# A change to a kernel

A Trainium2 kernel in raw Bass. Each change is traced through the code before it is run; then its result is given, and at the end why.

## The inputs

From the reference program:

~~~python
D_MODEL = 1024
BATCH = 1
SEQ = 512
DEPTH = 2
D_MIX = D_MODEL
D_FF = 4 * D_MODEL
NORM_EPS = 1e-5
SHORT_CONV = 4
ATT_HEAD_DIM = 64
ATT_Q_HEADS = (D_MIX // 2) // ATT_HEAD_DIM
ATT_KV_HEADS = ATT_Q_HEADS // 4
ATT_WINDOW = 128
ROPE_THETA = 500000.0
ROPE_DIM = ATT_HEAD_DIM // 4
ML_HEADS = 4
ML_V_DIM = (D_MIX // 2) // ML_HEADS
ML_QK_DIM = ML_V_DIM // 2
ML_CHUNK = 128
ML_NORM_EPS = 1e-6
SSM_HEAD_DIM = 64
SSM_HEADS = (D_MIX // 2) // SSM_HEAD_DIM
SSM_GROUPS = 2
SSM_STATE = 128
SSM_CHUNK = 128
RW_HEAD_DIM = 64
RW_HEADS = (D_MIX // 2) // RW_HEAD_DIM
RW_DECAY_LORA = 64
RW_AAA_LORA = 64
RW_GATE_LORA = 128
RW_LN_EPS = 64e-5
N_EVEN = (DEPTH + 1) // 2
N_ODD = DEPTH // 2
ATT_Q_W = ATT_Q_HEADS * ATT_HEAD_DIM
ATT_KV_W = ATT_KV_HEADS * ATT_HEAD_DIM
ML_QK_W = ML_HEADS * ML_QK_DIM
ML_V_W = ML_HEADS * ML_V_DIM
EVEN_IN = ATT_Q_W + 2 * ATT_KV_W + 2 * ML_QK_W + 2 * ML_V_W + 2 * ML_HEADS
EVEN_OUT = ATT_Q_W + ML_V_W
SSM_INNER = SSM_HEADS * SSM_HEAD_DIM
~~~

The reference program's inputs, by name, type and shape:

~~~text
x: float32 [1, 512, 1024]
mix_norm: float32 [2, 1024]
mlp_norm: float32 [2, 1024]
w_up: float32 [2, 1024, 4096]
w_down: float32 [2, 4096, 1024]
e_w_in: float32 [1, 1024, 2312]
e_w_out: float32 [1, 1024, 1024]
att_sinks: float32 [1, 8]
ml_conv_w: float32 [1, 4, 512]
ml_conv_b: float32 [1, 512]
ml_i_bias: float32 [1, 4]
ml_f_bias: float32 [1, 4]
ml_norm: float32 [1, 512]
o_w_in: float32 [1, 1024, 3336]
o_w_out: float32 [1, 1024, 1024]
ssm_conv_w: float32 [1, 4, 1024]
ssm_conv_b: float32 [1, 1024]
ssm_dt_bias: float32 [1, 8]
ssm_a_log: float32 [1, 8]
ssm_d: float32 [1, 8]
ssm_norm: float32 [1, 512]
rw_mu: float32 [1, 1792]
rw_w0: float32 [1, 512]
rw_w2: float32 [1, 64, 512]
rw_a0: float32 [1, 512]
rw_a2: float32 [1, 64, 512]
rw_g2: float32 [1, 128, 512]
rw_k_k: float32 [1, 512]
rw_k_a: float32 [1, 512]
rw_r_k: float32 [1, 8, 64]
rw_ln_w: float32 [1, 512]
rw_ln_b: float32 [1, 512]
final_norm: float32 [1024]
~~~

## The kernel

This version passes the check below. Parts that the changes do not touch are left out, as marked.

~~~python
from contextlib import ExitStack
import numpy as np
import concourse.bass as bass
from concourse import mybir
F32 = mybir.dt.float32
F32R = mybir.dt.float32r
ALU = mybir.AluOpType
ACT = mybir.ActivationFunctionType
AX = mybir.AxisListType
P = 128
T = 512
NT = T // P
D = 1024
KT = D // P
FF = 4096
SW = P
RING = 4
CUT = 2
NBANK = 8
BANK = 512
NEG = -1.0e30
HUGE = 1.0e38
DECAY_K = float(np.exp(np.float32(-0.5)))
SUB = 32
HALF = P // 2
# ... lines 26 to 28 left out
    half = 8
# ... lines 30 to 45 left out
    first = np.where((k > _row) & (k <= _row + P) & (k >= P), 0.0, NEG)
# ... lines 47 to 67 left out
def _offsets(cols):
    at, out = 0, {}
    for name, a in cols:
        out[name] = (at, a.shape[1])
        at += a.shape[1]
    return out, at
MAIN_COLS, EVEN_COLS = _const_columns()
MAIN_AT, MAIN_W = _offsets(MAIN_COLS)
EVEN_AT, EVEN_W = _offsets(EVEN_COLS)
STACK_A = [("mix_norm", 16), ("mlp_norm", 16), ("final_norm", 8), ("ml_conv_w", 16), ("ml_conv_b", 4),
           ("ssm_conv_w", 32), ("ssm_conv_b", 8)]
STACK_B = [("rw_mu", 14), ("rw_w0", 4), ("rw_a0", 4), ("rw_k_k", 4), ("rw_k_a", 4), ("rw_r_k", 4)]
ROWS = [("att_sinks", 8), ("ml_i_bias", 4), ("ml_f_bias", 4), ("ssm_dt_bias", 8), ("ssm_a_log", 8), ("ssm_d", 8),
        ("ml_norm", 512), ("ssm_norm", 512), ("rw_ln_w", 512), ("rw_ln_b", 512)]
def _starts(spec):
    at, out = 0, {}
    for name, n in spec:
        out[name] = at
        at += n
    return out, at
A_AT, A_N = _starts(STACK_A)
B_AT, B_N = _starts(STACK_B)
R_AT, R_N = _starts(ROWS)
E_GATES, E_Q, E_K, E_VA, E_QK, E_V, E_O = 2304, 0, 512, 640, 768, 1280, 1792
GATE_SLOT = E_GATES + 8 - P
EVEN_SLOTS = ([(GATE_SLOT, ("f", "gates"))] + [(E_QK + P * j, ("qk", j)) for j in range(4)]
              + [(E_K, ("k",)), (E_VA, ("f", "v_att"))] + [(E_Q + P * j, ("q", j)) for j in range(4)]
              + [(E_V + P * j, ("f", "v", j)) for j in range(4)] + [(E_O + P * j, ("f", "o", j)) for j in range(4)])
O_Z, O_XBC, O_DT, O_RW = 0, 512, 1536, 1544
RW_ORDER = [12, 13] + list(range(4, 8)) + list(range(4)) + list(range(8, 12))
ODD_SLOTS = ([(O_DT, ("f", "dt"))] + [(O_XBC + P * j, ("xbc", j)) for j in range(8)]
# ... lines 99 to 145 left out
    after = {14: ("ssd_front", 0), 16: ("ssd_back", 0), 17: ("ssd_front", 1), 19: ("ssd_back", 1),
             20: ("ssd_front", 2), 22: ("ssd_back", 2), 23: ("ssd_front", 3), 25: ("ssd_back", 3)}
# ... lines 148 to 159 left out
def rwkv_chunks():
    def heads(n, first, last):
        for hh in range(first, last):
            yield "mats", n, hh // 2, hh % 2
# ... lines 164 to 167 left out
        for half in range(2):
            yield "pt", n, 0, half
        for half in range(2):
            yield "d", n, half
            yield "dt_", n, 0, half
        for half in range(2):
            yield "pt", n, 1, half
        for half in range(2):
# ... lines 176 to 189 left out
SCALED_TILES = [key[1:] for _, key in ODD_SLOTS if key[0] == "f"]
STAGE_AT = 13056
ARENA = STAGE_AT + 2 * P
class Plan:
    def __init__(self):
        self.turns = [0] * NBANK
        self.at = {}
        self.next = 0
    def put(self, *key, bank=None, times=1):
        if bank is None:
            bank = self.next
            self.next = (self.next + 1) % NBANK
        assert key not in self.at, key
        self.at[key] = (bank, self.turns[bank])
        self.turns[bank] += times
def make_plan():
    plan = Plan()
    put = plan.put
    for k in range(KT):
        put("x", k)
    for layer in range(2):
# ... lines 211 to 248 left out
        else:
# ... lines 250 to 282 left out
                put("g_tok", n)
            inv_bank = plan.at["kk_inv", 0][0]
            for f in range(4):
                for par in range(2):
                    put("sub", f, par, bank=(inv_bank + par + (2 if f == 3 else 0)) % NBANK)
                if f == 0:
                    for n in range(NT):
                        put("rv_tok", n, bank=plan.at["g_tok", n][0])
            put("bonus")
            for item in rwkv_chunks():
                put(*item)
            for f in range(4):
                put("y_rw", f)
        for j in range(KT):
            put("out", layer, j, bank=j)
        put("norm", 2 * layer + 1, bank=NBANK - 1)
        for j in range(8):
            put("mlp", layer, j, bank=j, times=8)
    put("norm", 4)
    for t in range(NT):
        for half in range(2):
            put("result", t, half)
    return plan
def trunk(nc, dram, out):
    PLAN = make_plan()
    with ExitStack() as ctx:
        def sb(name, width):
            return ctx.enter_context(nc.sbuf_tensor(name, [P, width], F32))
        def sem(name):
            return ctx.enter_context(nc.semaphore(name))
        def cut(tile, at, *shape):
            n = int(np.prod(shape))
            v = tile[:, at:at + n]
            if len(shape) == 2:
                v = v.rearrange("p (a b) -> p a b", b=shape[1])
            if len(shape) == 3:
                v = v.rearrange("p (a b c) -> p a b c", b=shape[1], c=shape[2])
            return v
        ps = ctx.enter_context(nc.psum_tensor("ps", [P, NBANK, BANK], F32))
        h_t = sb("h", KT * T)
        y_t = sb("y_mix", KT * T)
        raw_w = sb("raw_w", RING * KT * SW)[:, :].rearrange("p (r k c) -> p r k c", r=RING, c=SW)
        def sbr(stack, name, width):
            return stack.enter_context(nc.sbuf_tensor(name, [P, width], F32R))
# ... lines 327 to 332 left out
        rwkv_raw = sb("rwkv_raw", 14 * (T + 1))
        with ExitStack() as inner:
            hn_hi = sbr(inner, "hn_hi", KT * T)[:, :].rearrange("p (k t) -> p k t", t=T)
            hn_lo = sbr(inner, "hn_lo", KT * T)[:, :].rearrange("p (k t) -> p k t", t=T)
        late = sb("late", 2 * KT * T)
        with ExitStack() as inner:
            hid_hi = sbr(inner, "hid_hi", KT * T)[:, :].rearrange("p (k t) -> p k t", t=T)
            hid_lo = sbr(inner, "hid_lo", KT * T)[:, :].rearrange("p (k t) -> p k t", t=T)
        arena = sb("arena", ARENA)
        rms_t = sb("rms", T)[:, :]
        relu_t = sb("relu", 2 * T)[:, :].rearrange("p (a t) -> p a t", a=2)
        lora = sb("lora", 512 * 2)
        h = cut(h_t, 0, KT, T)
        y_mix = cut(y_t, 0, KT, T)
        def const(name):
            at, w = MAIN_AT[name]
            return main_t[:, at:at + w]
        ident, ones, upper, blocks = const("ident"), const("ones"), const("upper"), const("blocks")
        eps = const("eps")
        def col_a(name, i):
            return cols_t[:, A_AT[name] + i:A_AT[name] + i + 1]
        def col_b(name, i):
            return cols_t[:, A_N + B_AT[name] + i:A_N + B_AT[name] + i + 1]
        def row(name, width):
            return rows_t[:, R_AT[name]:R_AT[name] + width]
        def over(ap, axis, n):
            v = ap.unsqueeze(axis)
            shape = list(v.shape)
            shape[axis] = n
            return v.to_broadcast(shape)
        def h8(ap):
            return ap.rearrange("p (c d) -> p c d", d=64)
        bank_full = [sem(f"bank_full{b}") for b in range(NBANK)]
        bank_free = [sem(f"bank_free{b}") for b in range(NBANK)]
# ... lines 367 to 376 left out
        out_done = sem("out_done")
# ... lines 378 to 380 left out
        squared = sem("squared")
        rms_root = sem("rms_root")
        normed = sem("normed")
        summed = sem("summed")
        scaled = sem("scaled")
        high = sem("high")
        hid_square, hid_high, hid_ready = sem("hid_square"), sem("hid_high"), sem("hid_ready")
        def bank(key):
            return ps[:, PLAN.at[key][0], :]
        def free(eng, *key):
            b, turn = PLAN.at[key]
            if turn:
                eng.wait_ge(bank_free[b], turn)
            return ps[:, b, :]
        def full(eng, *key):
            b, turn = PLAN.at[key]
            eng.wait_ge(bank_full[b], turn + 1)
            return ps[:, b, :]
        def drained(eng, *key):
            b, turn = PLAN.at[key]
            eng.wait_ge(bank_free[b], turn + 1)
        def full_sem(*key):
            return bank_full[PLAN.at[key][0]]
        def free_sem(*key):
            return bank_free[PLAN.at[key][0]]
        base = {}
        n_slots = 0
        for layer in range(2):
# ... lines 409 to 415 left out
        for layer in range(2):
# ... lines 417 to 424 left out
        def take(*shape):
            at = pos[0]
            pos[0] += int(np.prod(shape))
            assert pos[0] <= STAGE_AT, pos[0]
            return cut(arena, at, *shape)
        even_t = take(EVEN_W)
        def even_const(name):
            at, w = EVEN_AT[name]
            return even_t[:, at:at + w]
# ... lines 434 to 458 left out
        def tiny(*shape):
            at = sm_at[0]
            sm_at[0] += int(np.prod(shape))
            assert sm_at[0] <= 640
            return cut(small, at, *shape)
        a_mx, a_nm, a_se, a_rs, a_es, a_l = (tiny(3, 4) for _ in range(6))
        fg, af, lf, li, gg, gmax, cmx, mx, marr, mm, dfa, dfb, wi_arg, em_arg = (tiny(NT, 4) for _ in range(14))
# ... lines 466 to 525 left out
        names = ("att_max att_exp att_probs halo rope_done v_ones conv_ready silu_done soft_e soft_l lf_ready "
                 "g_diag m_diag m_ready wl_ready mexp k_scaled qkw_ready c_ready n_keep hm_done ln_root o_sig "
                 "y_ml_ready ssm_conv ssm_silu s_soft_e s_soft_l da_ready acum_args acum_exps s_diag s_masked "
                 "s_decay s_m_ready xdt_ready s_new s_yprod z_silu s_root y_ssm_ready mixed tanh_done gd_sig "
                 "cum_args cum_exps kk_sq rk_ready scales tilde s_rw_ready ln2_var ln2_root y_rw_ready x_out "
                 "kkraw inv_zero inv_filled omka_ready f_scaled x_out_right root_inverted sub_turned k_gained "
                 "kk_inverted tilde_kr o_gained y_ml_gated affine_made ml_normed affine_step").split()
        S = {n: sem(n) for n in names}
        block = ctx.enter_context(nc.Block())
        @block.sync
        def _(sp):
            sp.dma_start(x_tok_in, dram["x"][0].rearrange("(n p) d -> p n d", p=P)).then_inc(x_in, 16)
            sp.dma_start(main_t[:, 0:2 * P], dram["main_const"][:, 0:2 * P]).then_inc(ident_in, 16)
            def load(n, src):
                if n >= RING:
                    sp.wait_ge(w_cut, n - RING + 1)
                sp.dma_start(raw_w[:, n % RING], src).then_inc(w_full[n % RING], 16)
            for layer in range(2):
                for j, (c0, _) in enumerate(EVEN_SLOTS if layer == 0 else ODD_SLOTS):
                    load(base["in", layer] + j, w_in[layer][:, c0:c0 + SW].rearrange("(k p) c -> p k c", p=P))
                for j in range(KT):
                    load(base["out", layer] + j,
                         w_out[layer][:, j * SW:(j + 1) * SW].rearrange("(k p) c -> p k c", p=P))
                up = dram["w_up"][layer].rearrange("(k p) c -> p k c", p=P)
                down = dram["w_down"][layer].rearrange("(k p) c -> p k c", p=P)
                b0 = base["mlp", layer]
                with sp.Fori(0, 4) as i:
                    for s in range(16):
                        sp.wait_ge(w_cut, i * 16 + (b0 + s - RING + 1))
                        src = (up[:, :, bass.ds(i * (KT * SW) + s * SW, SW)] if s < 8 else
                               down[:, bass.ds(i * KT, KT), (s - 8) * SW:(s - 7) * SW])
                        sp.dma_start(raw_w[:, (b0 + s) % RING], src).then_inc(w_full[(b0 + s) % RING], 16)
            for t in range(NT):
                sp.wait_ge(S["x_out"], t + 1)
                sp.wait_ge(S["x_out_right"], t + 1)
                sp.dma_start(out[0, t * P:(t + 1) * P, :], arena[:, t * D:(t + 1) * D]).then_inc(out_done, 16)
            sp.wait_ge(out_done, 16 * NT)
        @block.gpsimd
        def _(pool):
            n_stack = 0
            nc.gpsimd.memset(arena[:, STAGE_AT:STAGE_AT + 2 * P], 0.0).then_inc(stack_zero, 1)
            pool.wait_ge(stack_zero, 1)
            for tile, spec, at in ((arena[:, STAGE_AT:STAGE_AT + P], STACK_A, A_AT),
                                   (arena[:, STAGE_AT + P:STAGE_AT + 2 * P], STACK_B, B_AT)):
                for name, n in spec:
                    a = dram[name]
                    axes = " ".join("abcd"[:len(a.shape)])
                    flat = a.rearrange(axes + " -> (" + axes + ")") if len(a.shape) > 1 else a
                    pool.dma_start(tile[at[name]:at[name] + n, :], flat.rearrange("(n p) -> n p", p=P)
                                   ).then_inc(stack_in, 16)
                    n_stack += 1
            pool.dma_start(main_t[:, 2 * P:], dram["main_const"][:, 2 * P:]).then_inc(main_in, 16)
            pool.dma_start(even_t, dram["even_const"]).then_inc(even_in, 16)
            for name, n in ROWS:
                pool.dma_start(row(name, n), dram[name][0:1, :].to_broadcast([P, n])).then_inc(rows_in, 16)
# ... lines 581 to 583 left out
            def low_part(n):
                nc.gpsimd.tensor_tensor(w_lo[:, n % CUT], raw_w[:, n % RING], w_hi[:, n % CUT].bitcast(F32), ALU.subtract
                                        ).then_inc(w_cut, 1)
            for layer in range(2):
                for n in range(base["in", layer], base["mlp", layer]):
                    pool.wait_ge(w_high, n + 1)
                    low_part(n)
# ... lines 591 to 631 left out
        N_STACK = len(STACK_A) + len(STACK_B)
        stage_a, stage_b = arena[:, STAGE_AT:STAGE_AT + P], arena[:, STAGE_AT + P:STAGE_AT + 2 * P]
        @block.tensor
        def _(pe):
            mm = nc.tensor.matmul
            def close(ins, *key):
                ins.then_inc(full_sem(*key), 1)
            def turn(key, parts):
                o = free(pe, *key)
                for j, src in enumerate(parts):
                    ins = nc.tensor.transpose(o[:, j * P:(j + 1) * P], src, ident)
                close(ins, *key)
            def norm(i):
                o = free(pe, "norm", i)
                pe.wait_ge(summed, KT * (i + 1))
                close(mm(o, ones, rms_t, start=True, stop=True), "norm", i)
            def products(pairs):
                for k in range(KT):
                    o, (a_hi, a_lo), (b_hi, b_lo) = pairs(k)
                    mm(o, a_hi, b_hi, start=(k == 0), stop=False)
                    mm(o, a_hi, b_lo, start=False, stop=False)
                    ins = mm(o, a_lo, b_hi, start=False, stop=(k == KT - 1))
                return ins
            def feature_tile(o, slot, hi, lo, before=None):
                def pairs(k):
                    if before:
                        before(k)
                    return o, (w_hi[:, slot, k, :], w_lo[:, slot, k, :]), (hi[:, k, :], lo[:, k, :])
                return products(pairs)
            def operand_ready(phase):
                return lambda k: pe.wait_ge(normed, KT * phase + k + 1)
            def project_in(layer, j):
                n = base["in", layer] + j
                key = (EVEN_SLOTS if layer == 0 else ODD_SLOTS)[j][1]
                pe.wait_ge(w_cut, n + 1)
                close(feature_tile(free(pe, *key), n % CUT, hn_hi, hn_lo,
                                   before=operand_ready(3 * layer) if j == 0 else None), *key)
            def turn_projected(layer, key, buf):
                if layer == 0:
                    drained(pe, "f", *key)
                else:
                    pe.wait_ge(S["f_scaled"], SCALED_TILES.index(key) + 1)
                turn(key, [f_tile[layer][:, buf, t * P:(t + 1) * P] for t in range(NT)])
            def project_out(layer):
                for j in range(KT):
                    n = base["out", layer] + j
                    pe.wait_ge(w_cut, n + 1)
                    close(feature_tile(free(pe, "out", layer, j), n % CUT, hid_hi, hid_lo,
                                       before=operand_ready(3 * layer + 1) if j == 0 else None), "out", layer, j)
            def mlp(layer):
                b0 = base["mlp", layer]
                def pass_of(i, first):
                    for s in range(16):
                        n = b0 + s
                        b, t0 = PLAN.at["mlp", layer, s % 8]
                        pe.wait_ge(w_cut, i * 16 + (n + 1))
                        pe.wait_ge(bank_free[b], i * 2 + (t0 + s // 8))
                        if s < 8:
                            ins = feature_tile(ps[:, b, :], n % CUT, hn_hi, hn_lo,
                                               before=operand_ready(3 * layer + 2) if first and s == 0 else None)
                        else:
                            ins = feature_tile(ps[:, b, :], n % CUT, hid_hi, hid_lo, before=(
                                lambda k: pe.wait_ge(hid_ready, i * 8 + (32 * layer + k + 1))) if s == 8 else None)
                        ins.then_inc(bank_full[b], 1)
                        if first and s == 0:
                            norm(2 * layer + 1)
                pass_of(0, True)
                with pe.Fori(1, 4) as i:
                    pass_of(i, False)
            def even():
                dup = even_const("dup").rearrange("p (g m) -> p g m", g=2)
                turned = 0
                for item in even_front():
                    kind, u = item[0], item[1]
                    n, g = (u // 2, u % 2) if kind in ("score", "att_out") else (None, None)
                    if kind == "slot":
                        project_in(0, u)
                    elif kind == "turn":
                        turn_projected(0, u, turned % 2)
                        turned += 1
                    elif kind == "rope":
                        drained(pe, *(("q", u) if u < 4 else ("k",)))
                        pe.wait_ge(even_in, 16)
                        close(mm(free(pe, "rope", u), even_const("rot"), qk_raw[:, u, :], start=True, stop=True),
                              "rope", u)
                    elif kind == "dup":
                        pe.wait_ge(S["rope_done"], 1)
                        close(mm(free(pe, "dup", u), dup[:, u, :], k_rot, start=True, stop=True), "dup", u)
# ... lines 720 to 797 left out
            def odd():
# ... lines 799 to 898 left out
                for item in rwkv_chunks():
# ... lines 900 to 979 left out
                    elif kind == "y":
                        drained(pe, "u", n)
                        o = free(pe, "y", n)
                        for f in range(4):
                            c = slice(f * P, (f + 1) * P)
                            if n:
                                mm(o[:, c], raw[:, f, rtok], s_rw[:, n % 2, c], start=True, stop=True,
                                   skip_group_check=True)
                            for par in range(2):
                                hh = 2 * f + par
                                c = slice(hh * 64, hh * 64 + 64)
                                mm(o[:, c], mats[:, hh, 2, :], v_tok[:, n, c], start=(n == 0), stop=True,
                                   skip_group_check=True)
                                ins = mm(o[:, c], mats[:, hh, 3, :], neg_u[:, c], start=False, stop=True,
                                         skip_group_check=True)
                        close(ins, "y", n)
                    else:
# ... lines 997 to 999 left out
                        for f in range(4):
                            c = slice(f * P, (f + 1) * P)
                            mm(o[:, c], k_tok[:, n % 2, c], v_tok[:, n, c], start=True, stop=False)
                            ins = mm(o[:, c], bb_tok[:, n % 2, c], neg_u[:, c], start=False, stop=True)
                        close(ins, "s_rw", n)
                pe.wait_ge(S["y_rw_ready"], NT)
                for f in range(4):
                    turn(("y_rw", f), [y_rw[:, n, f * P:(f + 1) * P] for n in range(NT)])
            pe.wait_ge(ident_in, 16)
            pe.wait_ge(x_in, 16)
            for k in range(KT):
                turn(("x", k), [x_tok_in[:, n, k * P:(k + 1) * P] for n in range(NT)])
            for layer in range(2):
                if layer == 0:
                    norm(0)
                    pe.wait_ge(stack_in, 16 * N_STACK)
                    for key, tile in (("stack_a", stage_a), ("stack_b", stage_b)):
                        close(nc.tensor.transpose(free(pe, key)[:, 0:P], tile, ident), key)
                    pe.wait_ge(main_in, 16)
                (even if layer == 0 else odd)()
                project_out(layer)
                mlp(layer)
            pe.wait_ge(summed, KT * 5)
            o = free(pe, "norm", 4)
            for t in range(NT):
                ins = mm(o[:, t:t + 1], rms_t[:, t * P:(t + 1) * P], ones[:, 0:1], start=True, stop=True)
            close(ins, "norm", 4)
            pe.wait_ge(normed, KT * 7)
            for t in range(NT):
                for half in range(2):
                    turn(("result", t, half), [y_mix[:, 4 * half + j, t * P:(t + 1) * P] for j in range(4)])
        @block.scalar
        def _(act):
            steps = [0]
            A = nc.scalar.activation
            def link(ins):
                steps[0] += 1
                ins.then_inc(act_step, 1)
                act.wait_ge(act_step, steps[0])
            def drain(dst, *key, src=None, scale=1.0):
                o = full(act, *key)
                A(dst, o if src is None else src, ACT.Copy, scale=scale).then_inc(free_sem(*key), 1)
            next_slot = [0]
            def high_part(n):
                A(w_hi[:, n % CUT], raw_w[:, n % RING], ACT.Copy).then_inc(w_high, 1)
            def cut_next():
                n = next_slot[0]
                if n == n_slots:
                    return
                next_slot[0] += 1
                act.wait_ge(w_full[n % RING], 16 * (n // RING + 1))
                if n >= CUT:
                    b, turn = slot_use[n - CUT]
                    act.wait_ge(bank_full[b], turn + 1)
                    act.wait_ge(w_cut, n - CUT + 1)
                high_part(n)
            def square(i, k):
                n = KT * i + k
                if k >= 2:
                    act.wait_ge(summed, n - 1)
                A(relu_t[:, k % 2, :], h[:, k, :], ACT.Square).then_inc(squared, 1)
            def norm(i):
                o = full(act, "norm", i)
                A(rms_t, o, ACT.Sqrt, scale=1.0 / D, bias=eps[:, 0:1]).then_inc(free_sem("norm", i), 1)
            def cut_normed():
                for k in range(KT):
                    act.wait_ge(scaled, k + 1)
                    A(hn_hi[:, k, :], relu_t[:, k % 2, :], ACT.Copy).then_inc(high, 1)
            def cut_mixed(turned):
                for k in range(4):
                    A(hid_hi[:, k, :], y_mix[:, k, :], ACT.Copy).then_inc(high, 1)
                for f in range(4):
                    drain(y_mix[:, 4 + f, :], turned, f)
                for f in range(4):
                    drained(act, turned, f)
                    A(hid_hi[:, 4 + f, :], y_mix[:, 4 + f, :], ACT.Copy).then_inc(high, 1)
            def high_gained(gain, j):
                k = j % KT
                A(hn_hi[:, k, :], h[:, k, :], ACT.Copy, scale=col_a(gain, j)).then_inc(high, 1)
            def project_out(layer):
                for k in range(KT):
                    if k < KT - 1:
                        cut_next()
                    drained(act, "out", layer, k)
                    high_gained("mlp_norm", 8 * layer + k)
                    if k == KT - 1:
                        cut_next()
                    square(2 * layer + 1, k)
            def mlp(layer):
                def hidden(i, j):
                    b, t0 = PLAN.at["mlp", layer, j]
                    act.wait_ge(bank_free[b], i * 2 + (t0 + 1))
                    A(relu_t[:, j % 2, :], relu_t[:, j % 2, :], ACT.Square).then_inc(hid_square, 1)
                    act.wait_ge(hid_square, i * 8 + (32 * layer + j + 1))
                    A(hid_hi[:, j, :], relu_t[:, j % 2, :], ACT.Copy).then_inc(hid_high, 1)
                b0 = base["mlp", layer]
                assert next_slot[0] == b0 + CUT
                def pass_of(i, first):
                    for s in range(16):
                        n = b0 + s + CUT
                        b, t0 = PLAN.at["mlp", layer, s % 8]
                        act.wait_ge(w_full[n % RING], i * (16 * 16 // RING) + 16 * (n // RING + 1))
                        act.wait_ge(bank_full[b], i * 2 + (t0 + s // 8 + 1))
                        act.wait_ge(w_cut, i * 16 + (n - CUT + 1))
                        high_part(n)
                        if first and s == 0:
                            norm(2 * layer + 1)
                        if s < 8:
                            hidden(i, s)
                pass_of(0, True)
                with act.Fori(1, 3) as i:
                    pass_of(i, False)
                next_slot[0] += 48
                for s in range(16):
                    if s < 15:
                        cut_next()
                    if s < 8:
                        hidden(3, s)
                    else:
                        b, t0 = PLAN.at["mlp", layer, s - 8]
                        act.wait_ge(bank_free[b], t0 + 8)
                        if layer == 0:
                            high_gained("mix_norm", 8 + s - 8)
                        if s == 15:
                            cut_next()
                        square(2 * layer + 2, s - 8)
# ... lines 1126 to 1138 left out
            def column_block(tile, j):
                return tile[:, :, j * P:(j + 1) * P]
            turned = 0
            f_count = 0
            def drain_feature(layer, key, buf):
                drain(f_tile[layer][:, buf, :], *key)
# ... lines 1145 to 1210 left out
            def ml_root(n):
                act.wait_ge(S["hm_done"], n + 1)
                A(mv[:, 4 * n:4 * n + 4, 1], mv[:, 4 * n:4 * n + 4, 1], ACT.Sqrt, bias=eps[:, 1:2]).then_inc(S["ln_root"], 1)
# ... lines 1214 to 1226 left out
            def ssm_squares(n):
                act.wait_ge(S["z_silu"], n + 1)
                for g in range(2):
                    link(A(z_tok[:, n, g * 256:(g + 1) * 256], s_y[:, n, g * 256:(g + 1) * 256], ACT.Square,
                           accum_out=gss[:, 2 * n + g:2 * n + g + 1]))
# ... lines 1232 to 1294 left out
            o = full(act, "kk_sum")
            A(rms_t[0:8, :], o[0:8, :], ACT.Sqrt).then_inc(free_sem("kk_sum"), 1)
            def ln_root(n):
                act.wait_ge(S["ln2_var"], n + 1)
                A(lnv[:, n, :], lnv[:, n, :], ACT.Sqrt, scale=1.0 / 64, bias=eps[:, 2:3]).then_inc(S["ln2_root"], 1)
            def sub_blocks(f, par):
                o = full(act, "sub", f, par).rearrange("p (n s) -> p n s", n=NT)
                for q in range(P // SUB):
                    rows = slice(q * SUB, (q + 1) * SUB)
                    ins = A(sub_tok[rows, :, 2 * f + par::8].rearrange("p s n -> p n s"), o[rows, :, rows], ACT.Copy,
                            scale=-1.0)
                ins.then_inc(free_sem("sub", f, par), 1)
# ... lines 1307 to 1339 left out
            def turned(n):
                if n >= 2:
                    full(act, "s_rw", n - 2)
                drain(k_tok[:, n % 2, :], "rk_tok", n)
                drain(bb_tok[:, n % 2, :], "rb_tok", n)
            def fill_inverses(n):
                for i, (src, dst) in enumerate(((inv_cols, inv_t), (inv_rows, inv_d))):
                    act.wait_ge(S["inv_zero"], 2 * n + i + 1)
                    for q in range(P // SUB):
                        rows = slice(q * SUB, (q + 1) * SUB)
                        ins = A(dst[rows, :, rows], src[rows, :, n * 8:n * 8 + 8].rearrange("p c j -> p j c"), ACT.Copy)
                    ins.then_inc(S["inv_filled"], 1)
# ... lines 1352 to 1378 left out
            o = full(act, "norm", 4)
            A(token_root, o[:, 0:NT], ACT.Sqrt, scale=1.0 / D, bias=eps[:, 0:1]).then_inc(free_sem("norm", 4), 1)
            act.wait_ge(S["root_inverted"], 1)
            for t in range(NT):
                o = full(act, "result", t, 0)
                A(arena[:, t * D:t * D + 512], o, ACT.Copy, scale=token_root[:, t:t + 1]).then_inc(S["x_out"], 1)
        @block.vector
        def _(dve):
            steps = [0]
            V = nc.vector
            def link(ins):
                steps[0] += 1
                ins.then_inc(dve_step, 1)
                dve.wait_ge(dve_step, steps[0])
            def sum_squares(i, k):
                n = KT * i + k
                dve.wait_ge(squared, n + 1)
                if k:
                    dve.wait_ge(summed, n)
                    V.tensor_tensor(rms_t, rms_t, relu_t[:, k % 2, :], ALU.add).then_inc(summed, 1)
                else:
                    V.tensor_copy(rms_t, relu_t[:, k % 2, :]).then_inc(summed, 1)
            def norm(i):
                drained(dve, "norm", i)
                link(V.reciprocal(rms_t, rms_t))
                if i == 0:
                    drained(dve, "stack_a")
                    drained(dve, "stack_b")
                    dve.wait_ge(main_in, 16)
                if i:
                    return
                for k in range(KT):
                    if k >= 2:
                        low(i, k - 2)
                    V.scalar_tensor_tensor(out=relu_t[:, k % 2, :], in0=h[:, k, :], scalar=col_a("mix_norm", k),
                                           in1=rms_t, op0=ALU.mult, op1=ALU.mult
                                           ).then_inc(scaled, 1)
                low(i, KT - 2)
                low(i, KT - 1)
            def low(i, k):
                phase = [0, 2, 3, 5][i]
                dve.wait_ge(high, KT * phase + k + 1)
                V.tensor_tensor(hn_lo[:, k, :], relu_t[:, k % 2, :], hn_hi[:, k, :].bitcast(F32), ALU.subtract
                                ).then_inc(normed, 1)
                dve.wait_ge(normed, KT * phase + k + 1)
            def low_mixed(layer):
                if layer == 1:
                    for f in range(4):
                        full(dve, "y_rw", f)
                for k in range(KT):
                    dve.wait_ge(high, KT * (3 * layer + 1) + k + 1)
                    V.tensor_tensor(hid_lo[:, k, :], y_mix[:, k, :], hid_hi[:, k, :].bitcast(F32), ALU.subtract
                                    ).then_inc(normed, 1)
            def low_gained(phase, gain, j):
                k = j % KT
                dve.wait_ge(high, KT * phase + k + 1)
                V.scalar_tensor_tensor(out=hn_lo[:, k, :], in0=h[:, k, :], scalar=col_a(gain, j),
                                       in1=hn_hi[:, k, :].bitcast(F32), op0=ALU.mult, op1=ALU.subtract
                                       ).then_inc(normed, 1)
            def project_out(layer):
                low_mixed(layer)
                for k in range(KT):
                    o = full(dve, "out", layer, k)
                    V.tensor_tensor(h[:, k, :], h[:, k, :], o, ALU.add).then_inc(free_sem("out", layer, k), 1)
                    low_gained(3 * layer + 2, "mlp_norm", 8 * layer + k)
                    sum_squares(2 * layer + 1, k)
            def mlp(layer):
                def hidden(i):
                    for j in range(8):
                        b, t0 = PLAN.at["mlp", layer, j]
                        dve.wait_ge(bank_full[b], i * 2 + (t0 + 1))
                        V.scalar_tensor_tensor(out=relu_t[:, j % 2, :], in0=ps[:, b, :], scalar=0.0, in1=rms_t,
                                               op0=ALU.max, op1=ALU.mult).then_inc(bank_free[b], 1)
                        dve.wait_ge(hid_high, i * 8 + (32 * layer + j + 1))
                        V.tensor_tensor(hid_lo[:, j, :], relu_t[:, j % 2, :], hid_hi[:, j, :].bitcast(F32), ALU.subtract
                                        ).then_inc(hid_ready, 1)
                        dve.wait_ge(hid_ready, i * 8 + (32 * layer + j + 1))
                def add(i, j):
                    b, t0 = PLAN.at["mlp", layer, j]
                    dve.wait_ge(bank_full[b], i * 2 + (t0 + 2))
                    V.tensor_tensor(h[:, j, :], h[:, j, :], ps[:, b, :], ALU.add).then_inc(bank_free[b], 1)
                dve.wait_ge(summed, KT * (2 * layer + 2))
                def final(j):
                    if layer == 0:
                        low_gained(3, "mix_norm", 8 + j)
                        sum_squares(2, j)
                    else:
                        sum_squares(4, j)
                        V.tensor_scalar(y_mix[:, j, :], h[:, j, :], col_a("final_norm", j), None, ALU.mult
                                        ).then_inc(normed, 1)
                with dve.Fori(0, 3) as i:
                    hidden(i)
                    for j in range(8):
                        add(i, j)
                hidden(3)
                for j in range(8):
                    add(3, j)
                    final(j)
            def conv(dst, src, w, b, i, tiles, signal):
                link(V.tensor_scalar(dst, src[:, 0:T], col_a(w, i), col_a(b, i), ALU.mult, ALU.add))
                for tap in range(1, 4):
                    ins = V.scalar_tensor_tensor(out=dst, in0=src[:, tap:tap + T], scalar=col_a(w, tap * tiles + i),
                                                 in1=dst, op0=ALU.mult, op1=ALU.add)
                    if tap < 3:
                        link(ins)
                    else:
                        ins.then_inc(signal, 1)
            drained(dve, "x", KT - 1)
            for k in range(KT):
                sum_squares(0, k)
            norm(0)
            V.memset(k_dup[:, :, 0:P], 0.0).then_inc(S["halo"], 1)
            V.memset(v_dup[:, 0, :, :], 0.0).then_inc(S["halo"], 1)
# ... lines 1492 to 1513 left out
            def diag(dst, col, signal):
                V.tensor_tensor(dst.rearrange("p (a t) -> p a t", a=4), over(ident, 1, 4), over(col, 2, P), ALU.mult
                                ).then_inc(signal, 1)
# ... lines 1517 to 1519 left out
            def gate_maxima(n):
                o = full(dve, "g_row", n).rearrange("p (a t) -> p a t", a=4)
                link(V.tensor_reduce(gmax[:, n, :], o, AX.X, ALU.max))
                V.tensor_tensor(mtmp[:, n % 2, :].rearrange("p (a t) -> p a t", a=4), o, over(const("add_ts"), 1, 4),
                                ALU.add).then_inc(free_sem("g_row", n), 1)
                drained(dve, "g_row", n)
                link(V.tensor_reduce(cmx[:, n, :], mtmp[:, n % 2, :].rearrange("p (a t) -> p a t", a=4), AX.X, ALU.max))
                if n + 2 < NT:
                    diag(dg[:, n % 2, :], gg[:, n + 2, :], S["g_diag"])
            mm_ = mm
            def maxima_tables():
# ... lines 1531 to 1540 left out
                link(V.tensor_tensor(em_arg, b_, mm_, ALU.add))
                V.tensor_scalar(em_arg, em_arg, -1.0, None, ALU.mult).then_inc(S["m_ready"], 1)
                for n in range(2):
                    diag(dg[:, n % 2, :], mm_[:, n, :], S["m_diag"])
            def weight_exponents(n):
                o = full(dve, "m_row", n).rearrange("p (a t) -> p a t", a=4)
                if n >= 2:
                    dve.wait_ge(S["n_keep"], n - 1)
                V.tensor_tensor(mtmp[:, n % 2, :].rearrange("p (a t) -> p a t", a=4), over(const("add_st"), 1, 4), o,
                                ALU.subtract).then_inc(free_sem("m_row", n), 1)
                drained(dve, "m_row", n)
                dve.sem_inc(S["wl_ready"], 1)
                if n + 2 < NT:
                    diag(dg[:, n % 2, :], mm_[:, n + 2, :], S["m_diag"])
            dve.wait_ge(even_in, 16)
            cos, sin = even_const("cos"), even_const("sin")
            for i in (4, 0, 1, 2, 3):
                dst = q_rot[:, i, :] if i < 4 else k_rot
                drained(dve, *(("q", i) if i < 4 else ("k",)))
                o = full(dve, "rope", i)
                V.tensor_tensor(relu_t[:, i % 2, :], o, sin, ALU.mult).then_inc(free_sem("rope", i), 1)
                link(V.tensor_tensor(dst, qk_raw[:, i, :], cos, ALU.mult))
                drained(dve, "rope", i)
                V.tensor_tensor(dst, dst, relu_t[:, i % 2, :], ALU.add).then_inc(S["rope_done"], 1)
            sinks = row("att_sinks", 8)
            band, first = even_const("band"), even_const("first")
# ... lines 1567 to 1587 left out
            def att_norm(u):
                b = u % 3
                dve.wait_ge(S["att_exp"], u + 1)
                link(V.tensor_tensor(a_l[:, b, :], a_rs[:, b, :], a_es[:, b, :], ALU.add))
                link(V.reciprocal(a_l[:, b, :], a_l[:, b, :]))
                V.tensor_tensor(att_p[b], att_p[b], over(a_l[:, b, :], 2, 256), ALU.mult
                                ).then_inc(S["att_probs"], 1)
# ... lines 1595 to 1717 left out
            def scale_projected(ap, *key):
                drained(dve, *key)
                return V.tensor_tensor(ap, ap, rms_t, ALU.mult)
            def scale_feature_tile(key):
                j = SCALED_TILES.index(key)
                scale_projected(f_tile[1][:, j % 2, :], "f", *key).then_inc(S["f_scaled"], 1)
# ... lines 1724 to 1742 left out
            link(V.tensor_tensor(dsx, acum[:, 1, :], acum[:, 0, :], ALU.subtract))
            V.tensor_scalar(nacum, acum[:, 0, :], -1.0, None, ALU.mult).then_inc(S["acum_args"], 1)
            dve.wait_ge(S["acum_exps"], 1)
            a4 = acum[:, 0, :].rearrange("p (n b c) -> p n b c", n=NT, b=2)
# ... lines 1747 to 1777 left out
            def shift(i):
                link(scale_projected(raw[:, i, 1:], "rw", i))
                mixed[0] += 1
                link(V.tensor_tensor(relu_t[:, 1, :], raw[:, i, 0:T], raw[:, i, 1:], ALU.subtract))
                V.scalar_tensor_tensor(out=raw[:, i, 1:], in0=relu_t[:, 1, :], scalar=col_b("rw_mu", i),
                                             in1=raw[:, i, 1:], op0=ALU.mult, op1=ALU.add).then_inc(S["mixed"], 1)
                dve.wait_ge(S["mixed"], mixed[0])
# ... lines 1785 to 1835 left out
            link(V.tensor_scalar(rms_t[0:8, :], rms_t[0:8, :], 1e-12, None, ALU.max))
            V.reciprocal(rms_t[0:8, :], rms_t[0:8, :]).then_inc(S["kk_inverted"], 1)
            def running_decay(f):
                b = f % 2
# ... lines 1840 to 1889 left out
            def masked(n, f, par):
                o = full(dve, "mats", n, f, par)
                V.scalar_tensor_tensor(out=mats[:, 2 * f + par].rearrange("p a b -> p (a b)"), in0=o, scalar=HUGE,
                                       in1=const("four"), op0=ALU.min, op1=ALU.mult
                                       ).then_inc(free_sem("mats", n, f, par), 1)
# ... lines 1895 to 1911 left out
            def zero_inverses(n):
                if n:
                    full(dve, "u", n - 1)
                    V.memset(inv_t, 0.0).then_inc(S["inv_zero"], 1)
                V.memset(inv_d, 0.0).then_inc(S["inv_zero"], 1)
            def ln_stats(n):
                drained(dve, "y", n)
                y8 = h8(y_rw[:, n, :])
                link(V.tensor_reduce(lnm[:, n, :], y8, AX.X, ALU.add))
                link(V.tensor_scalar(lnm[:, n, :], lnm[:, n, :], 1.0 / 64, None, ALU.mult))
                link(V.tensor_tensor(y8, y8, over(lnm[:, n, :], 2, 64), ALU.subtract))
                link(V.tensor_tensor(t1, y_rw[:, n, :], y_rw[:, n, :], ALU.mult))
                V.tensor_reduce(lnv[:, n, :], h8(t1), AX.X, ALU.add).then_inc(S["ln2_var"], 1)
            def ln_out(n):
                dve.wait_ge(S["ln2_root"], n + 1)
                link(V.reciprocal(lnv[:, n, :], lnv[:, n, :]))
                y = y_rw[:, n, :]
                link(V.tensor_tensor(h8(y), h8(y), over(lnv[:, n, :], 2, 64), ALU.mult))
                dve.wait_ge(S["affine_made"], n + 1)
                link(V.tensor_tensor(y, y, g_tok[:, n, :], ALU.mult))
                V.tensor_tensor(y, y, y_term[:, n % 2, :], ALU.add).then_inc(S["y_rw_ready"], 1)
# ... lines 1933 to 1935 left out
                def every_second(ap, b):
                    return ap.rearrange("p a (i b c) -> p a i b c", b=2, c=SUB)[:, :, :, b, :]
                def heads4(ap, b):
                    return every_second(ap.rearrange("p (a t) -> p a t", a=4), b)
# ... lines 1940 to 1986 left out
            for t in range(NT):
                o = full(dve, "result", t, 1)
                V.tensor_scalar(arena[:, t * D + 512:(t + 1) * D], o, token_root[:, t:t + 1], None, ALU.mult
                                ).then_inc(S["x_out_right"], 1)
PARAMS = ["x", "w_up", "w_down", "e_w_in", "e_w_out", "o_w_in", "o_w_out", "rw_w2", "rw_a2", "rw_g2"]
def kernel(**inputs):
# ... lines 1993 to 2000 left out
    for name, a in data.items():
        arrays[f"in_{name}"] = a
        dram[name] = nc.dram_tensor(f"in_{name}", a.shape, mybir.dt.from_np(a.dtype), kind="ExternalInput").ap()
    out = nc.dram_tensor("out_0", (1, T, D), F32, kind="ExternalOutput").ap()
# ... lines 2005 to 2008 left out
~~~

## The check

Each version is built for the chip and then run in the instruction-level simulator with its race detector on. The run must end, and the outputs must be finite and agree with the reference within bounds. A version can fail by a data race, a semaphore race, a deadlock, NaN or inf, wrong values, a read of memory that it has not written, or a refusal by the build. The simulator fills memory that was never written with NaN and refuses most reads of bytes that still belong to an earlier tile.

## Change 1, to the kernel above

~~~diff
--- before.py
+++ after.py
@@ -298,10 +298,12 @@
         put("norm", 2 * layer + 1, bank=NBANK - 1)
         for j in range(8):
             put("mlp", layer, j, bank=j, times=8)
-    put("norm", 4)
+    put("norm", 4, bank=3)
+    for t in range(NT - 1):
+        put("result", t, 0, bank=t)
     for t in range(NT):
-        for half in range(2):
-            put("result", t, half)
+        put("result", t, 1, bank=4 + t)
+    put("result", NT - 1, 0, bank=0)
     return plan
 def trunk(nc, dram, out):
     PLAN = make_plan()
@@ -556,10 +558,11 @@
                                down[:, bass.ds(i * KT, KT), (s - 8) * SW:(s - 7) * SW])
                         sp.dma_start(raw_w[:, (b0 + s) % RING], src).then_inc(w_full[(b0 + s) % RING], 16)
             for t in range(NT):
-                sp.wait_ge(S["x_out"], t + 1)
-                sp.wait_ge(S["x_out_right"], t + 1)
-                sp.dma_start(out[0, t * P:(t + 1) * P, :], arena[:, t * D:(t + 1) * D]).then_inc(out_done, 16)
-            sp.wait_ge(out_done, 16 * NT)
+                for half, made in enumerate(("x_out", "x_out_right")):
+                    sp.wait_ge(S[made], t + 1)
+                    sp.dma_start(out[0, t * P:(t + 1) * P, half * 512:(half + 1) * 512],
+                                 arena[:, t * D + half * 512:t * D + (half + 1) * 512]).then_inc(out_done, 16)
+            sp.wait_ge(out_done, 16 * 2 * NT)
         @block.gpsimd
         def _(pool):
             n_stack = 0
@@ -680,7 +683,7 @@
                                        before=operand_ready(3 * layer + 1) if j == 0 else None), "out", layer, j)
             def mlp(layer):
                 b0 = base["mlp", layer]
-                def pass_of(i, first):
+                def pass_of(i, first, last=False):
                     for s in range(16):
                         n = b0 + s
                         b, t0 = PLAN.at["mlp", layer, s % 8]
@@ -695,9 +698,41 @@
                         ins.then_inc(bank_full[b], 1)
                         if first and s == 0:
                             norm(2 * layer + 1)
+                        if last and s == 13:
+                            pe.wait_ge(normed, KT * 6 + 4)
+                            for t in range(NT - 1):
+                                turn(("result", t, 0), result_parts(t, 0))
                 pass_of(0, True)
-                with pe.Fori(1, 4) as i:
+                with pe.Fori(1, 4 - layer) as i:
                     pass_of(i, False)
+                if layer:
+                    pass_of(3, False, last=True)
+            def result_parts(t, half):
+                return [y_mix[:, 4 * half + j, t * P:(t + 1) * P] for j in range(4)]
+            def finish():
+                n_sums = KT * 4
+                pe.wait_ge(summed, n_sums + KT - 1)
+                o = free(pe, "norm", 4)
+                for t in range(NT):
+                    mm(o[:, t:t + 1], rms_t[:, t * P:(t + 1) * P], ones[:, 0:1], start=(t == 0), stop=False,
+                       skip_group_check=True)
+                pe.wait_ge(normed, KT * 6 + 7)
+                for t in range(NT - 1):
+                    o = free(pe, "result", t, 1)
+                    for j, src in enumerate(result_parts(t, 1)[:3]):
+                        nc.tensor.transpose(o[:, j * P:(j + 1) * P], src, ident)
+                pe.wait_ge(squared, n_sums + KT)
+                o = bank(("norm", 4))
+                for t in range(NT):
+                    ins = mm(o[:, t:t + 1], relu_t[:, (KT - 1) % 2, t * P:(t + 1) * P], ones[:, 0:1], start=False,
+                             stop=True, skip_group_check=True)
+                close(ins, "norm", 4)
+                pe.wait_ge(normed, KT * 7)
+                for t in range(NT - 1):
+                    close(nc.tensor.transpose(bank(("result", t, 1))[:, 3 * P:], result_parts(t, 1)[3], ident),
+                          "result", t, 1)
+                turn(("result", NT - 1, 1), result_parts(NT - 1, 1))
+                turn(("result", NT - 1, 0), result_parts(NT - 1, 0))
             def even():
                 dup = even_const("dup").rearrange("p (g m) -> p g m", g=2)
                 turned = 0
@@ -1019,15 +1054,7 @@
                 (even if layer == 0 else odd)()
                 project_out(layer)
                 mlp(layer)
-            pe.wait_ge(summed, KT * 5)
-            o = free(pe, "norm", 4)
-            for t in range(NT):
-                ins = mm(o[:, t:t + 1], rms_t[:, t * P:(t + 1) * P], ones[:, 0:1], start=True, stop=True)
-            close(ins, "norm", 4)
-            pe.wait_ge(normed, KT * 7)
-            for t in range(NT):
-                for half in range(2):
-                    turn(("result", t, half), [y_mix[:, 4 * half + j, t * P:(t + 1) * P] for j in range(4)])
+            finish()
         @block.scalar
         def _(act):
             steps = [0]
@@ -1463,6 +1490,10 @@
                         low_gained(3, "mix_norm", 8 + j)
                         sum_squares(2, j)
                     else:
+                        if j == KT - 1:
+                            V.tensor_scalar(y_mix[:, j, :], h[:, j, :], col_a("final_norm", j), None, ALU.mult
+                                            ).then_inc(normed, 1)
+                            return
                         sum_squares(4, j)
                         V.tensor_scalar(y_mix[:, j, :], h[:, j, :], col_a("final_norm", j), None, ALU.mult
                                         ).then_inc(normed, 1)
~~~

### Trace

1. The hunks, in order.
 - make_plan: "norm",4 goes to bank 3; result(0..2,0) to banks 0..2; result(0..3,1) to banks 4..7; result(3,0) goes last, to bank 0.
 - sync: each output row block becomes two DMAs of 512 columns; the final wait becomes 16 * 2 * NT.
 - pe mlp: a `last` flag; layer 1 runs Fori(1, 3) and then an unrolled pass 3, which transposes three left halves after s == 13.
 - pe finish(): replaces the old tail. It touches rms_t, relu_t, y_mix, bank 3 and banks 4..7, 0, and waits on summed, squared and normed.
 - vector final(j): for layer 1 and j == 7, sum_squares is dropped and the function returns after writing y_mix.

2. Plan numbers. Let t0 be the turn of ("mlp",1,j) on its bank. `times=8` leaves turns at t0+8. So norm 4 has bank 3, turn t0+8; result(0,0) has bank 0, turn t0+8; result(1,0) and result(2,0) likewise on banks 1 and 2; result(t,1) has banks 4..7 at t0+8. result(3,0) is the second user of bank 0, at turn t0+9. `next` is not read after this point.

3. Output DMAs. Trip t=0 waits x_out>=1, then x_out_right>=1; t=3 waits 4 and 4. Each half is sent after its own writer. Eight DMAs add 128, and 16*2*4 = 128. The only wait on out_done is for the full total, so sharing the semaphore is harmless. Each source is [128, 512], legal.

4. Weight slots in the split pass. Pass 3 is called with a Python int, so w_cut is awaited at 48+n+1, as the loop gave for i=3. bank_free waits are 6+t0+s//8 and the hid_ready wait is 24+32+k+1. Layer 0 keeps Fori(1, 4). These match the old counts.

5. Can the wait after s == 13 block its own supply? `pe.wait_ge(normed, KT * 6 + 4)` asks for 52. Phases 0..5 give 48, and final(0..3) give four more. final(3) needs add(3,3), whose product s=11 is already issued, and squared 36. ACT reaches square(4,3) at s=11, where its cut_next waits on the product of s=11 at most. square(4,3) waits summed>=34, given by sum_squares(4,1). Products s=14 and 15 are not needed, so no cycle arises. PE then writes banks 0..2 once bank_free reaches t0+8, satisfied by add(3,0..2). y_mix[0..3] is complete at normed 52 and final(4..7) write other columns.

6. The norm sums. `pe.wait_ge(summed, n_sums + KT - 1)` is 39: 32 earlier plus sum_squares(4,0..6). rms_t then holds seven squares, and with j=7 skipped DVE does not add to it again before the norm. Bank 3 is free at t0+8 after add(3,3). The first matmul has start=True at t=0 only. The Trainium skill's PSUM page says that flag clears the written bits over the bank, and that later flagless writes overwrite where the bit is clear and set it. Thus columns 1..3 overwrite, and the second group of four adds onto set bits. Between the groups only banks 4..6 are written, so bank 3's bits survive. This sum comes out right.

7. The eighth square. square(4,7) waits summed>=38 and writes relu_t[:, 1, :]; squared reaches 40. PE waits `squared, n_sums + KT` = 40 and reads relu_t index (8-1)%2 = 1. The buffer's previous content, square 5, was consumed by sum 38. Ordered.

8. Right halves. normed>=55 covers final(0..6), hence tiles 4, 5 and 6 and the adds on banks 4..6. The fourth transpose waits for 56. bank_full for 4..6 is raised once, by the last transpose; result(3,1) uses bank 7 after add(3,7). ACT and DVE read other banks until their own full count arrives. No bank conflict found.

9. The changed final(7) on DVE. The neighbouring instructions are now
 `V.tensor_tensor(h[:, j, :], h[:, j, :], ps[:, b, :], ALU.add).then_inc(bank_free[b], 1)`
 and directly `V.tensor_scalar(y_mix[:, j, :], h[:, j, :], ...)`, both with j=7. What orders the read of h[:,7,:] after its write? For j=0..6 sum_squares(4,j) waits on squared, and ACT squares only after bank_free[b] >= t0+8, which is the add's own increment; that round trip orders the pair. For j=7 the call is gone, and no wait stands between add(3,7) and the read. The increment on bank_free[7] is awaited by ACT and PE, not by DVE. The Trainium skill's VectorE page says the pipeline drain does not make a same-engine read after write safe, and reports stale data when no semaphore stands between. Elsewhere the code closes such pairs with link(), `drained(dve, ...)` or a wait on its own counter. This pair stays open: a read after write on h[:,7,:] that nothing orders.

10. Last left half. `turn(("result", NT - 1, 0), ...)` calls free, which waits bank_free[0] >= t0+9. Who raises it past t0+8? The mlp gives four increments from hidden and four from add, reaching t0+8. The copy of result(0,0) is `A(arena[:, t * D:t * D + 512], ...).then_inc(S["x_out"], 1)`; it raises x_out, not bank_free. The printed DVE result loop raises x_out_right only. Before the change the eight results took eight different banks, the last returning to norm 4's bank, whose reader does increment free. Now PE stops there, ACT waits for result(3,0), x_out stays at 3 and sync never ends. Parts of the plan and of the two engines' programs are left out, but each printed drain raises the count once per turn.

11. Weighing. Two faults stand. The unordered h[:,7,:] read occurs on every schedule in DVE's program, before normed reaches 56. PE reaches the starved wait only after normed 56, so the hang comes later. The forecast is that the race detector stops on the h access first; the hang is the second choice.

Verdict before the run: it fails with a data race (chance of passing: 3 in 100).

### Result

The version failed with a data race.

~~~text
RaceCondition: Single-core race (core 0)
READ(h) without proper synchronization with prior op WRITE(h) which is DVE instruction #998, but this READ is only synchronized with DVE instructions through #995.
Prior Instruction I-10301 : DVE TensorTensor wait:S[bank_full7]>=62 out=[dt.float32@h_set+3584:[[4096, 128], [1, 512]]] in=[dt.float32@h_set+3584:[[4096, 128], [1, 512]], dt.float32@ps_set+3584:[[4096, 128], [1, 512]]] op=AluOpType.add  update:S[bank_free7]++1
Current Instruction I-10302 : DVE TensorScalarPtr out=[dt.float32@y_mix_set+3584:[[4096, 128], [1, 512]]] in=[dt.float32@h_set+3584:[[4096, 128], [1, 512]], dt.float32@cols_set+39:[[134, 128], [1, 1]]] op0=AluOpType.mult reverse0=False op1=AluOpType.bypass reverse1=False apply_transpose=False is_tensor_scalar_addr=False is_scalar_tensor_tensor=False is_tensor_tensor_scan=False negate_second_output=False  update:S[normed]++1
~~~

## Trying a fix

Step 9 found it: DVE #998 (I-10301) is `add(3,7)`, updating `bank_free7`; I-10302 reads `h_set+3584` into `y_mix`, synchronized only through #995. DVE must await that update. Step 10's starved bank 0 wait is mended too: bank 3's previous reader raises its free count.

~~~diff
--- before.py
+++ after.py
@@ -304,5 +304,5 @@
     for t in range(NT):
         put("result", t, 1, bank=4 + t)
-    put("result", NT - 1, 0, bank=0)
+    put("result", NT - 1, 0, bank=3)
     return plan
 def trunk(nc, dram, out):
@@ -1492,4 +1492,6 @@
                     else:
                         if j == KT - 1:
+                            b, t0 = PLAN.at["mlp", layer, j]
+                            dve.wait_ge(bank_free[b], t0 + 8)
                             V.tensor_scalar(y_mix[:, j, :], h[:, j, :], col_a("final_norm", j), None, ALU.mult
                                             ).then_inc(normed, 1)
~~~

The eighth `add` of bank 7 brings `bank_free` to `t0 + 8`, so the wait orders the read and needs nothing later. On bank 3, `norm 4` has turn `t0 + 8`; its Sqrt raises the count to `t0 + 9`, which `result(3,0)` awaits, and no cycle follows. The left-out DVE tail and the checks on the split accumulation remain the risk, a moderate one. Chance of passing: 87 in 100.

The patched version passed the check.

The run confirms that the two hunks together pass; neither ran alone, so the bank 3 hunk and the hang that it removes are not proven, and the patched version was not run on a chip. The new wait cures the race; the change loses only bank 0 for the last left half. With the tile left on bank 0, a PE wait for `S["x_out"]` at 1, in place of the `bank_free[0]` wait that `turn` makes through `free`, should also serve. "The eighth `add`" is false: four `hidden` and four `add` increments reach `t0 + 8`.

## Why change 1 failed

The Trainium skill's VectorE page says that the pipeline drain does not make a DVE read of what DVE has just written safe. The race detector asks that the pair be synchronized, here by a semaphore wait.

Before the change, `sum_squares(4, 7)` stood between the pair, and its `dve.wait_ge(squared, n + 1)` was the protection: ACT squares only after the add's own `bank_free` increment.

Chip: the page's stale cases are a `[P,1]` statistic and the tail of a tile. Two 512-column passes over the same bytes are neither, so harm is unclear.

The trace in hindsight. Step 9 decided it: "no wait stands between add(3,7) and the read" names exactly the reported pair, and its reason that j = 0..6 are safe holds. Step 10 leaned partly on left-out drains. Its hang, with PE waiting for `bank_free[0]` at t0+9 while the copy of result(0,0) raises only `S["x_out"]`, was never run: the race was met first, and the patched version moves that tile to bank 3, where the reader of norm 4 raises the free count.

To carry over. When a change removes a step between two instructions of one engine, check whether a wait inside it was the only thing ordering the second's read after the first's write. When a bank gains another user, check that its last reader raises the semaphore that user waits on.
